# A change to a kernel

A Trainium2 kernel in raw Bass. Each change is traced through the code before it is run; then its result is given, and at the end why.

## The inputs

From the reference program:

~~~python
D_MODEL = 1024
BATCH = 1
SEQ = 2048
DEPTH = 1
HEAD_DIM = 64
MIX_WIDTH = D_MODEL
RWKV_WIDTH = MIX_WIDTH // 2
ATTN_WIDTH = MIX_WIDTH - RWKV_WIDTH
RWKV_HEADS = RWKV_WIDTH // HEAD_DIM
ATTN_Q_HEADS = ATTN_WIDTH // HEAD_DIM
ATTN_KV_HEADS = 2
ATTN_GROUP = ATTN_Q_HEADS // ATTN_KV_HEADS
DECAY_LORA = 64
ICLR_LORA = 64
GATE_LORA = 128
N_DIRS = 2
WINDOW = 128
BLOCK = 128
REL_BUCKETS = 32
REL_MAX_DIST = 128
D_FF = ((8 * D_MODEL // 3 + 127) // 128) * 128
CONV_WIDTH = 3
NORM_EPS = 1e-6
LNX_EPS = 64e-5
RWKV_SPLITS = [RWKV_WIDTH, 2 * RWKV_WIDTH, 3 * RWKV_WIDTH,
               3 * RWKV_WIDTH + DECAY_LORA, 3 * RWKV_WIDTH + DECAY_LORA + ICLR_LORA]
RWKV_COLS = 3 * RWKV_WIDTH + DECAY_LORA + ICLR_LORA + GATE_LORA
KV_COLS = ATTN_KV_HEADS * HEAD_DIM
ATTN_COLS = ATTN_WIDTH + 2 * KV_COLS
N_IN = RWKV_COLS + ATTN_COLS
kernel_name = "hybrid_rwkv7_swa_convglu_encoder"
_drawn_inputs = setup_inputs
def setup_inputs(seed: int = 0) -> dict:
    key = jax.random.key(seed)
    ks = jax.random.split(key, 26)
    L, C = DEPTH, RWKV_WIDTH
    nrm = lambda k, shape, s: jax.random.normal(k, shape, jnp.float32) * s
    return {
        "x": nrm(ks[0], (BATCH, SEQ, D_MODEL), 1.0),
        "g_mix": 1.0 + nrm(ks[1], (L, D_MODEL), 0.02),
        "w_in": nrm(ks[2], (L, D_MODEL, N_IN), D_MODEL ** -0.5),
        "mu_prev": jax.random.uniform(ks[3], (L, RWKV_COLS), jnp.float32, 0.0, 0.5),
        "mu_next": jax.random.uniform(ks[4], (L, RWKV_COLS), jnp.float32, 0.0, 0.5),
        "w0": jax.random.uniform(ks[5], (L, N_DIRS, C), jnp.float32, -6.5, -1.0),
        "w2": nrm(ks[6], (L, N_DIRS, DECAY_LORA, C), 0.1),
        "a0": nrm(ks[7], (L, N_DIRS, C), 0.3),
        "a2": nrm(ks[8], (L, N_DIRS, ICLR_LORA, C), 0.5 * ICLR_LORA ** -0.5),
        "g2": nrm(ks[9], (L, GATE_LORA, C), GATE_LORA ** -0.5),
        "k_k": 0.85 + nrm(ks[10], (L, C), 0.05),
        "k_a": 1.0 + nrm(ks[11], (L, C), 0.05),
        "r_k": nrm(ks[12], (L, RWKV_HEADS, HEAD_DIM), 0.1),
        "lnx_w": 1.0 + nrm(ks[13], (L, C), 0.02),
        "lnx_b": nrm(ks[14], (L, C), 0.01),
        "q_gain": 1.0 + nrm(ks[15], (L, HEAD_DIM), 0.02),
        "k_gain": 1.0 + nrm(ks[16], (L, HEAD_DIM), 0.02),
        "rel_bias": nrm(ks[17], (REL_BUCKETS, ATTN_Q_HEADS), 0.3),
        "sink": nrm(ks[18], (L, ATTN_Q_HEADS), 0.5),
        "w_out": nrm(ks[19], (L, MIX_WIDTH, D_MODEL), MIX_WIDTH ** -0.5),
        "g_ffn": 1.0 + nrm(ks[20], (L, D_MODEL), 0.02),
        "w_up": nrm(ks[21], (L, D_MODEL, 2 * D_FF), D_MODEL ** -0.5),
        "conv_w": nrm(ks[22], (L, CONV_WIDTH, 2 * D_FF), CONV_WIDTH ** -0.5),
        "conv_b": nrm(ks[23], (L, 2 * D_FF), 0.01),
        "w_down": nrm(ks[24], (L, D_FF, D_MODEL), D_FF ** -0.5),
    }
def setup_inputs(seed=0):
    import zlib
    import numpy as np
    out = dict(_drawn_inputs(seed))
    spreads = {}
    factors = {'g_mix': 3.504,
     'w2': 4.276,
     'lnx_w': 28.062,
     'lnx_b': 60.821,
     'q_gain': 8.0,
     'k_gain': 8.0,
     'rel_bias': 7.87,
     'sink': 8.0,
     'g_ffn': 12.647,
     'conv_b': 24.917}
    for name, (base, spread) in spreads.items():
        noise = np.random.default_rng([zlib.crc32(name.encode()), seed]).standard_normal(out[name].shape)
        drawn = base * np.exp(spread * noise) if base else spread * noise
        out[name] = __import__('jax').numpy.asarray(drawn.astype(out[name].dtype))
    for name, factor in factors.items():
        out[name] = (out[name] * factor).astype(out[name].dtype)
    return out
~~~

## The kernel

This version passes the check below. Parts that the changes do not touch are left out, as marked.

~~~python
from contextlib import ExitStack
import numpy as np
import concourse.bass as bass
from concourse import mybir
ALU = mybir.AluOpType
ACT = mybir.ActivationFunctionType
AX_X = mybir.AxisListType.X
F32 = mybir.dt.float32
F32R = mybir.dt.float32r
P = 128
T = 2048
DM = 1024
# ... lines 13 to 15 left out
HD = 64
# ... lines 17 to 20 left out
L = 64
NCH = T // L
# ... lines 23 to 32 left out
def columns_at(widths):
    at, out = 0, {}
    for name, n in widths.items():
        out[name] = (at, at + n)
        at += n
    return out, at
# ... lines 39 to 59 left out
def semaphores(nc, ctx, phase, names):
    return {n: ctx.enter_context(nc.semaphore(f"{phase}_{n}")) for n in names}
# ... lines 62 to 64 left out
def norm_programs(K, S, x, loaded, gain, sq, inv, scaled, p_ss, hi, lo):
    at = lambda t, k, n: t[:, k, n * NT:(n + 1) * NT]
    def act_program(act):
# ... lines 68 to 83 left out
        for n in range(TN):
            for k in range(KD):
# ... lines 86 to 91 left out
                K.nc.scalar.copy(at(hi, k, n), scaled[:, k % 2]).then_inc(S["high"], 1)
# ... lines 93 to 100 left out
    def dve_program(dve):
        def low(g):
            k, n = g % KD, g // KD
            dve.wait_ge(S["high"], g + 1)
            K.nc.vector.tensor_tensor(at(lo, k, n), scaled[:, k % 2], at(hi, k, n).bitcast(F32),
# ... lines 106 to 131 left out
        S = semaphores(nc, ctx, "start", ["const_in", "rb_in", "x_in0", "x_in1", "x_in2", "x_in3", "ones_set",
                                          "bias_row", "bias_copied", "bias_out"] + NORM_SEMAPHORES)
# ... lines 134 to 188 left out
def attn_project_block(nc, K):
    with ExitStack() as ctx:
        sb = lambda n, s, t=F32: ctx.enter_context(nc.sbuf_tensor("attn_project_" + n, s, t))
        ps = lambda n, s: ctx.enter_context(nc.psum_tensor("attn_project_" + n, s, F32))
        S = semaphores(nc, ctx, "attn_project", ["w_in", "w_hi", "w_lo", "projected", "squared", "copied",
                                                 "summed", "rooted", "inverted", "normed", "turned",
                                                 "v_copied"])
# ... lines 196 to 206 left out
        with nc.Block() as block:
# ... lines 208 to 214 left out
            def _(pe):
# ... lines 216 to 221 left out
                def turn_v(n):
# ... lines 223 to 225 left out
                    for t in range(NT // P):
                        mm = pe.transpose(p_v[:, n % 2, t], raw[:, n % 2, t * P:(t + 1) * P], K.const("ident"))
                    mm.then_inc(S["turned"], 1)
                for m in range(QK + 1):
                    for n in range(TN):
# ... lines 231 to 235 left out
                        toks = slice(n * NT, (n + 1) * NT)
                        for k in range(KD):
                            if n == 0:
                                pe.wait_ge(S["w_lo"], m * KD + k + 1)
                            mm = product(pe, p_proj[:, g % 2], w_hi[:, k], w_lo[:, k], K.h_hi[:, k, toks],
                                         K.h_lo[:, k, toks], k == 0, k == KD - 1)
                            if n == TN - 1 or k == KD - 1:
                                mm.then_inc(S["projected"], 1)
# ... lines 244 to 308 left out
def attention_block(nc, K):
    HH = AH // 2
    with ExitStack() as ctx:
        sb = lambda n, s: ctx.enter_context(nc.sbuf_tensor("attention_" + n, s, F32))
        ps = lambda n, s: ctx.enter_context(nc.psum_tensor("attention_" + n, s, F32))
        S = semaphores(nc, ctx, "attention", [
            "bias_in", "q_zeroed", "sink_neg", "scored", "biased", "max", "neg_max", "exped", "turned",
            "turned_copied", "weighed", "out_turned", "out_copied", "out_saved"]
            + [f"{n}{j}" for j in range(2) for n in ("q_staged", "sink_sub", "sink_exp", "den", "den_inv", "normed")])
# ... lines 318 to 345 left out
        with nc.Block() as block:
            @block.sync
            def _(sp):
                rows = K.bias_rows
                for h in range(AH):
                    src = bass.AP(rows.tensor, h * P * 512 + 127, [[511, P], [1, 3 * P]])
# ... lines 352 to 360 left out
            def _(pe):
# ... lines 362 to 369 left out
                def turn(b, h):
# ... lines 371 to 373 left out
                    for c in range(lo // P, hi // P):
                        mm = pe.transpose(p_t[:, h % 2, c * P:(c + 1) * P],
                                          s_sb[:, h % 4, c * P:(c + 1) * P], ident)
                    mm.then_inc(S["turned"], 1)
                def weigh(b, h):
# ... lines 379 to 383 left out
                    for c in range(lo // P, hi // P):
                        v = K.v_tok[:, bass.ds(b - 1 + c, 1), :].rearrange("p a d -> p (a d)")
                        mm = pe.matmul(p_o[:, j, h % HH, :], prob_t[:, h % 2, c, :], v,
                                       start=(c == lo // P), stop=(c == hi // P - 1))
                    mm.then_inc(S["weighed"], 1)
                def turn_out(b):
# ... lines 390 to 392 left out
                    for u in range(RU):
                        mm = pe.transpose(p_ot[:, u, :],
                                          o_sb[:, 2 * u:2 * u + 2, :].rearrange("p a d -> p (a d)"), ident)
                    mm.then_inc(S["out_turned"], 1)
# ... lines 397 to 408 left out
            def _(act):
                act.wait_ge(S["q_zeroed"], 1)
                def stage(b, j):
                    rows = slice(HD * j, HD * j + HD)
                    wait(act, "scored", b * AH - AH + HH * j + HH)
                    nc.scalar.activation(q_heads[rows, HH * j:HH * j + HH, :],
                                         K.qk[rows, 0:HH, bass.ds(b * P, P)], ACT.Copy,
# ... lines 416 to 422 left out
                def sink_exp(b, j):
                    half = slice(HH * j, HH * j + HH)
# ... lines 425 to 460 left out
            def _(dve):
# ... lines 462 to 465 left out
                def sink_sub(b, j):
                    half = slice(HH * j, HH * j + HH)
# ... lines 468 to 471 left out
                def norm(b, j):
                    half = slice(HH * j, HH * j + HH)
# ... lines 474 to 512 left out
def rwkv_project_block(nc, K):
    RKV = 3 * RU
    with ExitStack() as ctx:
        sb = lambda n, s, t=F32: ctx.enter_context(nc.sbuf_tensor("rwkv_project_" + n, s, t))
        S = semaphores(nc, ctx, "rwkv_project", ["padded", "keep_a", "keep_set", "w_in", "w_hi", "w_lo"]
                       + [f"{n}{b}" for b in range(2)
                          for n in ("projected", "copied", "mixed0", "mixed1", "mixed2", "stored")]
                       + ["lora_copied"])
# ... lines 521 to 526 left out
        p_proj = ctx.enter_context(nc.psum_tensor("p_rwkv", [P, 2, TN, NT], F32))
# ... lines 528 to 530 left out
        with nc.Block() as block:
# ... lines 532 to 558 left out
            def _(pe):
                def tile(g, b, first, last):
                    pe.wait_ge(S["w_lo"], g * 2 + b + 1)
                    for n in range(TN):
                        if not first:
                            pe.wait_ge(S[f"copied{b}"], (g - 1) * TN + n + 1)
                        toks = slice(n * NT, (n + 1) * NT)
                        for k in range(KD):
                            mm = product(pe, p_proj[:, b, n], w_hi[:, b, k], w_lo[:, b, k],
                                         K.h_hi[:, k, toks], K.h_lo[:, k, toks], k == 0, k == KD - 1)
                        mm.then_inc(S[f"projected{b}"], 1)
# ... lines 570 to 630 left out
def gates_block(nc, K):
    CN = NT // L
    with ExitStack() as ctx:
# ... lines 634 to 637 left out
        S = semaphores(nc, ctx, "gates", by_pe + by_act
                       + ["kk", "kn", "w_in", "k_in0", "k_in1", "saved0", "saved1"])
# ... lines 640 to 654 left out
        with nc.Block() as block:
# ... lines 656 to 678 left out
            def _(pe):
                prime(pe, [S["lora"], S["ss"]])
                pe.wait_ge(S["w_in"], 16)
                def body(n, b, i):
                    for u in range(RU):
# ... lines 684 to 688 left out
                        if u == 0:
                            done(pe, "sq", n)
                            free(pe, "log", n)
                            for v in range(RU):
                                mm = pe.matmul(p_ss[:, v], K.const("heads_ones"), sq[:, v], start=True,
                                               stop=True)
                            mm.then_inc(S["ss"], 1)
                over(pe, body)
            @block.scalar
            def _(act):
                act.dma_start(lora[:, :, :], K.d["lora"]).then_inc(S["w_in"], 16)
                act.sem_inc(S["sig"], 4)
                prime(act, [S[n] for n in by_act if n != "sig"])
                def body(n, b, i):
                    done(act, "kk", n)
                    free(act, "ss", n)
                    nc.scalar.activation(sq[:, :, :], kk[:, b], ACT.Square).then_inc(S["sq"], 1)
                    act.wait_ge(S[f"saved{b}"], i * 48 + 16)
                    for u in range(RU):
                        for j in range(4):
                            act.wait_ge(S["lora"], n * 4 * RU + u * 4 + j + 2)
                            to = out[:, b, :, RU * (j + j // 2) + u, :]
                            nc.scalar.activation(to, by_chunk(p_lora[:, j]), ACT.Sigmoid,
                                                 bias=K.vec("a0" if j % 2 else "w0",
                                                            (j // 2) * RU + u)).then_inc(S["sig"], 1)
                    act.preload_act_table_set("natural_log_exp_and_others")
                    done(act, "ss", n)
                    act.wait_ge(S["kn"], n + 2)
                    nc.scalar.activation(inv[:, :, :], p_ss[:, :, :], ACT.Ln, bias=K.vec("tiny")).then_inc(
                        S["log"], 1)
                    done(act, "log", n)
                    nc.scalar.activation(inv[:, :, :], inv[:, :, :], ACT.Exp, scale=-0.5).then_inc(
                        S["inv"], 1)
                over(act, body)
            @block.gpsimd
            def _(pool):
                prime(pool, [S["kk"]])
                def body(n, b, i):
                    pool.wait_ge(S[f"k_in{b}"], i * 16 + 16)
                    free(pool, "kn", n)
                    free(pool, "sq", n)
                    for u in range(RU):
                        op = nc.gpsimd.tensor_tensor(
                            by_chunk(kk[:, b, u]), keys[:, b, :, u, :],
                            K.vec("k_k", u).unsqueeze(2).to_broadcast([P, CN, L]), ALU.mult)
                    op.then_inc(S["kk"], 1)
                over(pool, body)
            @block.vector
            def _(dve):
                dve.sem_inc(S["kn"], 2)
                def body(n, b, i):
                    dve.wait_ge(S[f"saved{b}"], i * 48 + 16)
                    done(dve, "kk", n)
                    done(dve, "inv", n)
                    for u in range(RU):
                        op = nc.vector.tensor_tensor(out[:, b, :, 2 * RU + u, :], by_chunk(kk[:, b, u]),
                                                     by_chunk(inv[:, u]), ALU.mult)
                    op.then_inc(S["kn"], 1)
                over(dve, body)
        end_phase(nc, S)
def recurrence_block(nc, K):
    NL = len(LEVELS)
    ND = NL - 1
    NDT = NL - 2
    LAST = NCH - 1
    with ExitStack() as ctx:
        def sb(n, *s):
            return [ctx.enter_context(nc.sbuf_tensor(f"rec_{n}{d}", [P, *s], F32)) for d in range(2)]
        def sems(*names):
            return {n: [ctx.enter_context(nc.semaphore(f"rec_{n}{d}")) for d in range(2)] for n in names}
        dma = sems("rkv_in")
        by_pe = sems("ab", "ak", "a", "vbd", "bt", "kt", "p", "dm", "dtm", "x", "z", "u", "h", "y")
        by_dve = sems("scan", "a_t", "r_t", "b_bd", "k_bd", "dec_live", "rb", "d0", "d1", "rk", "akb", "bb",
                      "dt0", "dt1", "dup", "dtup", "uc", "h1", "h2", "y_add")
        by_act = sems("dec", "grow", "v_bd", "a_bd", "r_bd", "asb", "vb", "kb", "pb", "xs", "zs")
        by_pool = sems("b1", "t1", "t2", "kd", "ct")
        S = {**dma, **by_pe, **by_dve, **by_act, **by_pool}
        init = ctx.enter_context(nc.semaphore("rec_init"))
        INIT = 14 + 16
        rkv = sb("rkv", 3 * RU, L)
        gat = sb("gat", 3 * RU, L)
        csum = sb("csum", RU, L)
        dec = sb("dec", RU, L + 1)
        grow = sb("grow", RU, L)
        b1 = sb("b1", RU, L)
        kd = sb("kd", RU, L)
        ar = sb("ar", RU, 2 * L)
        a_bd = sb("a_bd", RU, P)
        b_bd = sb("b_bd", RU, P)
        k_bd = sb("k_bd", RU, P)
        v_bd = sb("v_bd", RU, P)
        r_bd = sb("r_bd", RU, P)
        dec_live = sb("dec_live", RU)
        a_low = sb("a_low", RU, P)
        rb_bd = sb("rb_bd", RU, P)
        rk_bd = sb("rk_bd", RU, P)
        ak_bd = sb("ak_bd", RU, P)
        D = sb("D", RU, P)
        DT = sb("DT", RU, P)
        ct = sb("ct", NL, RU, P)
        vtok_bd = sb("vtok_bd", RU, P)
        btok_bd = sb("btok_bd", RU, P)
        ktok_bd = sb("ktok_bd", RU, P)
        pb = sb("pb", RU, P)
        xs = sb("xs", RU, P)
        us = sb("us", RU, P)
        H = sb("H", RU, P)
        mask_at, mask_cols = columns_at(MASK_COLS)
        masks = ctx.enter_context(nc.sbuf_tensor("rec_masks", [P, mask_cols], F32))
        mask_of = lambda n: masks[:, mask_at[n][0]:mask_at[n][1]]
        one_less_ka = ctx.enter_context(nc.sbuf_tensor("rec_oka", [P, RU], F32))
        bank = [[ctx.enter_context(nc.psum_tensor(f"rec_bank{j}{d}", [P, RU, P], F32)) for j in range(4)]
                for d in range(2)]
        turn = lambda ap, d: ap[:, :, ::-1] if d else ap
        over_units = lambda m: m.unsqueeze(1).to_broadcast([P, RU, m.shape[-1]])
        over_time = lambda v: v.unsqueeze(2).to_broadcast([P, RU, L])
        twice = lambda x: x.unsqueeze(2).to_broadcast([P, RU, 2, L])
        blocks2 = lambda m: m.rearrange("p (a t) -> p a t", a=2).unsqueeze(1).to_broadcast([P, RU, 2, L])
        halves2 = lambda x: x.rearrange("p u (a t) -> p u a t", a=2)
        R_, K_, V_ = (slice(RU * j, RU * j + RU) for j in range(3))
        group = lambda d, name: slice(RU * (GATES.index(name) - 2 * d), RU * (GATES.index(name) - 2 * d) + RU)
        decay_of = lambda d: gat[d][:, group(d, f"decay{d}")]
        iclr_of = lambda d: gat[d][:, group(d, f"iclr{d}")]
        kk_of = lambda d: gat[d][:, group(d, "kk")]
        HALVES = [(slice(64 * h, 64 * h + 64), slice(64 * h, 64 * h + 64)) for h in range(2)]
        def tokens(c, d):
            if d == 0:
                return bass.ds(c * L, L)
            return bass.ds((NCH - 1 - c) * L if isinstance(c, int) else c * -L + (NCH - 1) * L, L)
        def done(eng, name, d, c, j=0, per=1):
            eng.wait_ge(S[name][d], c * per + j + 2)
        def free(eng, name, d, c, j=0, per=1):
            eng.wait_ge(S[name][d], c * per + j + 1)
        def start_transpose(eng, tt, d, c):
            done(eng, "asb", d, c)
            eng.wait_ge(S["dm"][d], c * ND + 1)
            tt(DT[d][:, :, :], a_low[d][:, :, :], over_units(mask_of("pair_low2")), ALU.mult).then_inc(
                S["dt0"][d], 1)
            done(eng, "dt0", d, c)
            tt(DT[d][:, :, :], DT[d][:, :, :], over_units(K.const("ident")), ALU.add).then_inc(
                S["dt1"][d], 1)
        def chunks(eng, prep0, main):
            prep0(0)
            with eng.Fori(0, LAST) as c:
                main(c, True)
            main(LAST, False)
        with nc.Block() as block:
            @block.sync
            def _(sp):
                rkv_dram = K.rkv.rearrange("c p m t -> p c (m t)")
                gat_dram = K.gates.rearrange("c p m t -> p c (m t)")
                def load(c):
                    for d in range(2):
                        for n in ("v_bd", "scan", "kd", "b1", "r_t", "a_t"):
                            free(sp, n, d, c)
                        at = c if d == 0 else (NCH - 1 - c if isinstance(c, int) else c * -1 + (NCH - 1))
                        sp.dma_start(rkv[d][:, :, :].rearrange("p m t -> p (m t)"),
                                     rkv_dram[:, bass.ds(at, 1), :]).then_inc(S["rkv_in"][d], 16)
                        sp.dma_start(gat[d][:, :, :].rearrange("p m t -> p (m t)"),
                                     gat_dram[:, bass.ds(at, 1), 2 * d * RU * L:(2 * d + 3) * RU * L]).then_inc(
                            S["rkv_in"][d], 16)
                sp.dma_start(masks[:, :], K.d["masks"]).then_inc(init, 16)
                load(0)
                with sp.Fori(0, LAST) as c:
                    load(c + 1)
            @block.tensor
            def _(pe):
                for n in by_pe:
# ... lines 857 to 865 stand in the diff
                        mm = pe.transpose(to[:, u], x[:, u], ident)
                    return mm
                def main(c, nxt):
                    for d in range(2):
                        B = bank[d]
                        done(pe, "a_bd", d, c)
                        done(pe, "b_bd", d, c)
                        free(pe, "xs", d, c)
                        each(B[3], a_bd[d], b_bd[d]).then_inc(S["a"][d], 1)
# ... lines 875 to 884 stand in the diff
                    for d in range(2):
                        done(pe, "rb", d, c)
                        done(pe, "d0", d, c)
                        turned(bank[d][1], b_bd[d]).then_inc(S["bt"][d], 1)
                        done(pe, "rk", d, c)
                        done(pe, "akb", d, c)
                        turned(bank[d][2], k_bd[d]).then_inc(S["kt"][d], 1)
                        done(pe, "ct", d, c, 0, NL)
                        done(pe, "d1", d, c)
                        done(pe, "vb", d, c)
                        each(bank[d][0], ct[d][:, 0], D[d]).then_inc(S["p"][d], 1)
                    for l in range(NL):
                        if l > 0:
                            for d in range(2):
                                done(pe, "ct", d, c, l, NL)
                                done(pe, "dup", d, c, l - 1, ND)
                                each(bank[d][0], ct[d][:, l], D[d]).then_inc(S["p"][d], 1)
                        if l == 1:
                            for d in range(2):
# ... lines 904 to 912 stand in the diff
                                done(pe, "xs", d, c)
                                done(pe, "dtup", d, c, NDT - 1, NDT)
                                each(bank[d][2], D[d], xs[d]).then_inc(S["z"][d], 1)
                            for d in range(2):
                                done(pe, "pb", d, c, l, NL)
                                done(pe, "zs", d, c)
                                each(bank[d][0], pb[d], xs[d]).then_inc(S["u"][d], 1)
                            break
                        for d in range(2):
                            done(pe, "pb", d, c, l, NL)
                            if l == 0:
                                done(pe, "dt1", d, c)
                                done(pe, "bb", d, c)
                            else:
                                done(pe, "dtup", d, c, l - 1, NDT)
                            each(bank[d][1], DT[d], pb[d]).then_inc(S["dm"][d], 1)
                        if l < NDT:
                            for d in range(2):
                                if l == 0:
                                    done(pe, "kb", d, c)
                                each(bank[d][2], pb[d], DT[d]).then_inc(S["dtm"][d], 1)
# ... lines 934 to 951 stand in the diff
                    prime(act, S[n])
                act.wait_ge(init, INIT)
                def spread(dst, src):
                    for rows, cols in HALVES:
                        op = nc.scalar.copy(dst[rows, :, cols], src[rows])
                    return op
                def prep_decays(c, d):
                    done(act, "scan", d, c)
                    for n in ("a_t", "r_t", "dec_live"):
                        free(act, n, d, c)
                    nc.scalar.activation(dec[d][:, :, 1:L + 1], csum[d][:, :, :], ACT.Exp,
                                         scale=-KAPPA).then_inc(S["dec"][d], 1)
                    for n in ("b_bd", "k_bd"):
                        free(act, n, d, c)
                    nc.scalar.activation(grow[d][:, :, :], csum[d][:, :, :], ACT.Exp,
                                         scale=KAPPA).then_inc(S["grow"][d], 1)
                def prep_values(c, d):
                    act.wait_ge(S["rkv_in"][d], c * 32 + 32)
                    free(act, "vbd", d, c)
                    spread(v_bd[d], turn(rkv[d][:, V_], d)).then_inc(S["v_bd"][d], 1)
                def prep_spread(c, d):
                    done(act, "a_t", d, c)
                    free(act, "x", d, c)
                    spread(a_bd[d], ar[d][:, :, 0:L]).then_inc(S["a_bd"][d], 1)
                    done(act, "r_t", d, c)
                    free(act, "y", d, c)
                    spread(r_bd[d], ar[d][:, :, L:2 * L]).then_inc(S["r_bd"][d], 1)
                def main(c, nxt):
                    for d in range(2):
                        done(act, "a", d, c)
                        free(act, "ct", d, c, 0, NL)
                        free(act, "dt0", d, c)
                        nc.scalar.copy(a_low[d][:, :, :], bank[d][3][:, :, :]).then_inc(S["asb"][d], 1)
                        done(act, "vbd", d, c)
                        free(act, "y", d, c)
                        nc.scalar.copy(vtok_bd[d][:, :, :], bank[d][0][:, :, :]).then_inc(S["vb"][d], 1)
                    for d in range(2):
                        done(act, "kt", d, c)
                        free(act, "h", d, c)
                        nc.scalar.copy(ktok_bd[d][:, :, :], bank[d][2][:, :, :]).then_inc(S["kb"][d], 1)
                    for l in range(NL):
                        for d in range(2):
                            done(act, "p", d, c, l, NL)
                            if l == 0:
                                free(act, "u", d, c)
                            else:
                                done(act, "dm", d, c, l - 1, ND)
                            if 1 <= l <= NDT:
                                done(act, "dtm", d, c, l - 1, NDT)
                            nc.scalar.copy(pb[d][:, :, :], bank[d][0][:, :, :]).then_inc(S["pb"][d], 1)
                        if l == 1:
                            for d in range(2):
                                done(act, "x", d, c)
                                free(act, "u", d, c)
                                free(act, "uc", d, c)
                                nc.scalar.copy(xs[d][:, :, :], bank[d][3][:, :, :]).then_inc(S["xs"][d], 1)
                        if nxt:
                            for d in range(2):
                                if l == 1:
                                    prep_decays(c + 1, d)
                                if l == 2:
                                    prep_values(c + 1, d)
                    for d in range(2):
                        done(act, "z", d, c)
                        nc.scalar.copy(xs[d][:, :, :], bank[d][2][:, :, :]).then_inc(S["zs"][d], 1)
                    for d in range(2):
                        if nxt:
                            prep_spread(c + 1, d)
                def prep0(c):
                    for f in (prep_decays, prep_values, prep_spread):
                        for d in range(2):
                            f(c, d)
                chunks(act, prep0, main)
            @block.gpsimd
            def _(pool):
                for n in by_pool:
                    prime(pool, S[n])
                nc.gpsimd.memset(K.y[:, :, :], 0.0).then_inc(init, 1)
                pool.wait_ge(init, INIT)
                tt = nc.gpsimd.tensor_tensor
                def prep_iclr(c, d):
                    pool.wait_ge(S["rkv_in"][d], c * 32 + 32)
                    free(pool, "b_bd", d, c)
                    icl = turn(iclr_of(d), d)
                    tt(b1[d][:, :, :], icl, turn(kk_of(d), d), ALU.mult).then_inc(S["b1"][d], 1)
                    free(pool, "k_bd", d, c)
                    tt(kd[d][:, :, :], icl, over_time(K.vec("k_a")), ALU.mult).then_inc(S["t1"][d], 1)
                    done(pool, "t1", d, c)
                    tt(kd[d][:, :, :], kd[d][:, :, :], over_time(one_less_ka[:, :]), ALU.add).then_inc(
                        S["t2"][d], 1)
                    done(pool, "t2", d, c)
                    tt(kd[d][:, :, :], kd[d][:, :, :], turn(rkv[d][:, K_], d), ALU.mult).then_inc(
                        S["kd"][d], 1)
                def main(c, nxt):
                    for l in range(NL):
                        mask = mask_of("level_masks")[:, l * P:(l + 1) * P]
                        for d in range(2):
                            if l == 0:
                                done(pool, "asb", d, c)
                                pool.wait_ge(S["p"][d], c * NL + 1)
                            tt(ct[d][:, l], a_low[d][:, :, :], over_units(mask), ALU.mult).then_inc(
                                S["ct"][d], 1)
                            if l == 0 and d == 0:
                                start_transpose(pool, tt, d, c)
                        if nxt and l == 2:
                            for d in range(2):
                                prep_iclr(c + 1, d)
                def prep0(c):
                    for d in range(2):
                        prep_iclr(c, d)
                chunks(pool, prep0, main)
            @block.vector
            def _(dve):
                for n in by_dve:
                    prime(dve, S[n])
                for d in range(2):
                    for t in (a_bd, b_bd, k_bd, v_bd, r_bd, H):
                        nc.vector.memset(t[d][:, :, :], 0.0).then_inc(init, 1)
                    nc.vector.memset(dec[d][:, :, 0:1], 1.0)
                nc.vector.tensor_scalar(one_less_ka[:, :], K.vec("k_a"), -1.0, 1.0, ALU.mult,
                                        ALU.add).then_inc(init, 1)
                dve.wait_ge(init, INIT)
                tt = nc.vector.tensor_tensor
                def prep_scan(c, d):
                    dve.wait_ge(S["rkv_in"][d], c * 32 + 32)
                    free(dve, "grow", d, c)
                    for u in range(RU):
                        x = decay_of(d)[:, u]
                        op = nc.vector.tensor_tensor_scan(csum[d][:, u], mask_of("ones_row"),
                                                          x[:, ::-1] if d else x, 0.0, ALU.mult, ALU.add)
                    op.then_inc(S["scan"][d], 1)
                def prep_scaled(c, d):
                    done(dve, "dec", d, c)
                    for n in ("ak", "a_bd", "r_bd"):
                        free(dve, n, d, c)
                    nc.vector.scalar_tensor_tensor(out=ar[d][:, :, 0:L], in0=turn(kk_of(d), d), scalar=-1.0,
                                                   in1=dec[d][:, :, 0:L], op0=ALU.mult,
                                                   op1=ALU.mult).then_inc(S["a_t"][d], 1)
                    tt(ar[d][:, :, L:2 * L], turn(rkv[d][:, R_], d), dec[d][:, :, 1:L + 1],
                       ALU.mult).then_inc(S["r_t"][d], 1)
                    for n in ("grow", "b1", "kd"):
                        done(dve, n, d, c)
                    free(dve, "bt", d, c)
                    for rows, cols in HALVES:
                        op = tt(b_bd[d][rows, :, cols], b1[d][rows], grow[d][rows], ALU.mult)
                    op.then_inc(S["b_bd"][d], 1)
                    free(dve, "kt", d, c)
                    for rows, cols in HALVES:
                        op = tt(k_bd[d][rows, :, cols], kd[d][rows], grow[d][rows], ALU.mult)
                    op.then_inc(S["k_bd"][d], 1)
                def main(c, nxt):
                    ident = over_units(K.const("ident"))
                    for d in range(2):
                        free(dve, "h2", d, c)
                        nc.vector.tensor_copy(dec_live[d][:, :], dec[d][:, :, L]).then_inc(
                            S["dec_live"][d], 1)
                    for d in range(2):
                        B1, B2 = bank[d][1], bank[d][2]
                        done(dve, "ab", d, c)
                        free(dve, "u", d, c)
                        tt(halves2(D[d]), twice(B1[:, :, 0:L]), blocks2(mask_of("pair_up2")),
                           ALU.mult).then_inc(S["d0"][d], 1)
                        done(dve, "d0", d, c)
                        tt(D[d][:, :, :], D[d][:, :, :], ident, ALU.add).then_inc(S["d1"][d], 1)
                        free(dve, "y", d, c)
                        tt(halves2(rb_bd[d]), twice(B1[:, :, L:]), blocks2(mask_of("incl2")),
                           ALU.mult).then_inc(S["rb"][d], 1)
                        done(dve, "ak", d, c)
                        tt(halves2(rk_bd[d]), twice(B2[:, :, L:]), blocks2(mask_of("incl2")),
                           ALU.mult).then_inc(S["rk"][d], 1)
                        free(dve, "x", d, c)
                        tt(halves2(ak_bd[d]), twice(B2[:, :, 0:L]), blocks2(mask_of("strict2")),
                           ALU.mult).then_inc(S["akb"][d], 1)
                        if d == 1:
                            start_transpose(dve, tt, d, c)
                    for d in range(2):
                        done(dve, "bt", d, c)
                        free(dve, "h", d, c)
                        nc.vector.tensor_copy(btok_bd[d][:, :, :], bank[d][1][:, :, :]).then_inc(
                            S["bb"][d], 1)
                    for l in range(ND):
                        for d in range(2):
                            done(dve, "dm", d, c, l, ND)
                            tt(D[d][:, :, :], bank[d][1][:, :, :], D[d][:, :, :], ALU.add).then_inc(
                                S["dup"][d], 1)
                        if l < NDT:
                            for d in range(2):
                                done(dve, "dtm", d, c, l, NDT)
                                tt(DT[d][:, :, :], bank[d][2][:, :, :], DT[d][:, :, :], ALU.add).then_inc(
                                    S["dtup"][d], 1)
                        if nxt:
# ... lines 1143 to 1147 left out
                    for d in range(2):
                        done(dve, "u", d, c)
                        free(dve, "y", d, c)
                        tt(us[d][:, :, :], bank[d][0][:, :, :], xs[d][:, :, :], ALU.add).then_inc(S["uc"][d], 1)
                    for d in range(2):
                        done(dve, "y", d, c)
                        to = K.y[:, :, tokens(c, d)]
                        done(dve, "h", d, c)
                        tt(H[d][:, :, :], bank[d][1][:, :, :], H[d][:, :, :], ALU.add).then_inc(
                            S["h1"][d], 1)
                        for rows, cols in HALVES:
                            op = tt(to[rows], turn(bank[d][2][rows, :, cols], d), to[rows], ALU.add)
# ... lines 1160 to 1162 left out
                        tt(H[d][:, :, :], H[d][:, :, :],
# ... lines 1164 to 1169 left out
                chunks(dve, prep0, main)
        end_phase(nc, {(n, d): s[d] for n, s in S.items() for d in range(2)} | {"i": init})
def finish_rwkv_block(nc, K):
    STEPS = TN * RU
    with ExitStack() as ctx:
        sb = lambda n, s: ctx.enter_context(nc.sbuf_tensor("finish_" + n, s, F32))
        ps = lambda n, s: ctx.enter_context(nc.psum_tensor("finish_" + n, s, F32))
        S = semaphores(nc, ctx, "finish", [
            "mean", "square_mean", "dot", "gate", "centred", "norm0", "key3", "bonus", "with_bonus", "done",
            "squared", "log", "inv", "norm1", "key1", "key0", "key2", "attn_in", "w_in", "rkv_in0",
            "rkv_in1", "rest"])
# ... lines 1181 to 1197 left out
        toks = lambda n: slice(n * NT, (n + 1) * NT)
        loaded = lambda eng, n: eng.wait_ge(S[f"rkv_in{n % 2}"], 48 * (n // 2 + 1))
        with nc.Block() as block:
            @block.sync
            def _(sp):
                for n in range(TN):
                    at = slice(n * (NT // L), (n + 1) * (NT // L))
                    for name in ("bonus", "key3", "key2", "key0"):
                        done(sp, name, (n - 1) * RU - 1)
                    sp.dma_start(rkv[:, n % 2].rearrange("p c m t -> p c (m t)"),
                                 K.rkv.rearrange("c p m t -> p c (m t)")[:, at, :]).then_inc(
                        S[f"rkv_in{n % 2}"], 16)
                    for d in range(2):
                        g = GATES.index(f"iclr{d}") * RU * L
                        sp.dma_start(icl[:, n % 2, d].rearrange("p c m t -> p c (m t)"),
                                     K.gates.rearrange("c p m t -> p c (m t)")[:, at, g:g + RU * L]).then_inc(
# ... lines 1214 to 1307 left out
def out_project_block(nc, K):
    MP = KD // 2
    with ExitStack() as ctx:
        sb = lambda n, s, t=F32: ctx.enter_context(nc.sbuf_tensor("out_" + n, s, t))
        S = semaphores(nc, ctx, "out", ["w_in0", "w_in1", "x_in", "w_hi", "w_lo", "mix_hi", "mix_lo",
                                        "summed", "added", "saved"])
# ... lines 1314 to 1319 left out
        p_o = ctx.enter_context(nc.psum_tensor("out_p", [P, 2, TN, NT], F32))
        mix = lambda k: K.y[:, k] if k < RU else K.attn[:, k - RU]
        steps = [(mp, k) for mp in range(MP) for k in range(KD)]
        with nc.Block() as block:
# ... lines 1324 to 1341 left out
            def _(pe):
                for g, (mp, k) in enumerate(steps):
# ... lines 1344 to 1346 left out
                    for i in range(2):
                        for n in range(TN):
                            if k == 0 and mp >= 1:
                                pe.wait_ge(S["added"], ((mp - 1) * 2 + i) * TN + n + 1)
                            toks = slice(n * NT, (n + 1) * NT)
# ... lines 1352 to 1364 left out
            def _(dve):
# ... lines 1366 to 1375 left out
                for g, (mp, k) in enumerate(steps):
                    if g + 1 < len(steps):
                        split(g + 1)
                    if k == KD - 1:
                        dve.wait_ge(S["x_in"], 16 * (mp + 1))
                        for i in range(2):
                            for n in range(TN):
                                dve.wait_ge(S["summed"], g * SUMS + i * TN + n + 1)
                                toks = slice(n * NT, (n + 1) * NT)
# ... lines 1385 to 1387 left out
def second_norm_block(nc, K):
    with ExitStack() as ctx:
        sb = lambda n, s: ctx.enter_context(nc.sbuf_tensor("norm2_" + n, s, F32))
        S = semaphores(nc, ctx, "norm2", NORM_SEMAPHORES)
        sq = sb("sq", [P, 2, NT])
        inv = sb("inv", [P, 2, NT])
        p_ss = ctx.enter_context(nc.psum_tensor("norm2_p", [P, 2, NT], F32))
# ... lines 1395 to 1407 left out
def up_block(nc, K):
    with ExitStack() as ctx:
# ... lines 1410 to 1413 left out
        S = semaphores(nc, ctx, "up", by_dve + by_act + by_pe + ["w_in", "w_hi", "w_lo", "padded", "saved"])
# ... lines 1415 to 1420 left out
        p_u = ctx.enter_context(nc.psum_tensor("up_p", [P, 2, TN, NT], F32))
# ... lines 1422 to 1428 left out
        with nc.Block() as block:
# ... lines 1430 to 1449 left out
            def _(pe):
                prime(pe, [S[n] for n in by_pe])
                def body(j, last):
                    for half, c in enumerate("gv"):
                        pe.wait_ge(S["w_lo"], j * 2 + half + 1)
                        for n in range(TN):
                            toks = slice(n * NT, (n + 1) * NT)
                            pe.wait_ge(S["copied_" + c], j * TN + n + 1)
                            for k in range(KD):
                                mm = product(pe, p_u[:, half, n], w_hi[:, half, k], w_lo[:, half, k],
                                             K.h_hi[:, k, toks], K.h_lo[:, k, toks], k == 0, k == KD - 1)
                            mm.then_inc(S["proj_" + c], 1)
# ... lines 1462 to 1523 left out
def down_block(nc, K):
    SLOTS = FT // 2
    with ExitStack() as ctx:
        sb = lambda n, s, t=F32: ctx.enter_context(nc.sbuf_tensor("down_" + n, s, t))
        S = semaphores(nc, ctx, "down", [f"w_in{k}" for k in range(FT)] + [f"act_in{k}" for k in range(SLOTS)]
                       + ["x_in", "w_hi", "w_lo", "act_hi", "act_lo", "summed", "added", "saved"])
# ... lines 1530 to 1532 left out
        at = sb("act", [P, SLOTS, NT])
# ... lines 1534 to 1545 left out
        with nc.Block() as block:
            @block.sync
            def _(sp):
                sp.sem_inc(S["saved"], 16)
                def load_act(first, k):
                    sp.dma_start(at[:, k % SLOTS], act_dram[:, k, bass.ds(first, NT)]).then_inc(
# ... lines 1552 to 1579 left out
            def _(pe):
                def body(n, last):
                    for k in range(FT):
# ... lines 1583 to 1585 left out
                        for m in range(KD):
                            if k == 0:
                                pe.wait_ge(S["added"], n * KD + m + 1)
                            cols = slice(m * P, (m + 1) * P)
                            product(pe, p_d[:, m], w_hi[:, b, cols], w_lo[:, b, cols], at_hi[:, b],
# ... lines 1591 to 1593 left out
            def _(act):
                act.sem_inc(S["summed"], 2 * KD)
                def split(n, k):
# ... lines 1597 to 1600 left out
                    nc.scalar.copy(at_hi[:, k % 2], at[:, k % SLOTS]).then_inc(S["act_hi"], 1)
# ... lines 1602 to 1609 left out
            def _(dve):
                dve.sem_inc(S["added"], KD)
                def split(n, k):
# ... lines 1613 to 1616 left out
                    nc.vector.tensor_tensor(at_lo[:, k % 2], at[:, k % SLOTS], at_hi[:, k % 2].bitcast(F32),
# ... lines 1618 to 1635 left out
def build(nc, d, out):
# ... lines 1637 to 1643 left out
    K.bias_rows = nc.dram_tensor("bias_rows", [AH, P, 512], F32, kind=d["_scratch"]).ap()
    K.rkv = nc.dram_tensor("rkv_chunks", [NCH, P, 3 * RU, L], F32, kind=d["_scratch"]).ap()
    K.gates = nc.dram_tensor("gate_chunks", [NCH, P, len(GATES) * RU, L], F32, kind=d["_scratch"]).ap()
# ... lines 1647 to 1657 left out
def phases(nc, K):
    hold = lambda n, s, t=F32, side="left": nc.sbuf_tensor(n, s, t, side=side)
    wide = [P, KD, T]
    right = ExitStack()
    with hold("h_hi", wide, F32R) as K.h_hi, hold("h_lo", wide, F32R) as K.h_lo:
# ... lines 1663 to 1670 left out
    with hold("y", [P, RU, T]) as K.y:
        recurrence_block(nc, K)
        with hold("attn", [P, RU, T]) as K.attn:
            finish_rwkv_block(nc, K)
            right.close()
            K.x2 = right.enter_context(hold("x2", wide, F32, "right"))
            out_project_block(nc, K)
    with hold("h2_hi", wide, F32R) as K.h_hi, hold("h2_lo", wide, F32R) as K.h_lo:
# ... lines 1679 to 1682 left out
def kernel(**inputs):
# ... lines 1684 to 1691 left out
    def tiles(w, cols):
        w = w[:, cols]
# ... lines 1694 to 1716 left out
    laid = dict(
# ... lines 1718 to 1720 left out
        w_attn=tiles(w_in, _np.concatenate([qk_cols, rcols + 640 + _np.arange(128)])), w_rwkv=tiles(w_in, slice(0, rcols)),
        rel_bias=g["rel_bias"], lora=lora, g2=g["g2"][0],
        w_out=tiles(g["w_out"][0], slice(None)),
        w_up=_np.stack([tiles(w_up[:, :FT * 128], slice(None)), tiles(w_up[:, FT * 128:], slice(None))],
# ... lines 1725 to 1736 left out
~~~

## The check

Each version is built for the chip and then run in the instruction-level simulator with its race detector on. The run must end, and the outputs must be finite and agree with the reference within bounds. A version can fail by a data race, a semaphore race, a deadlock, NaN or inf, wrong values, a read of memory that it has not written, or a refusal by the build. The simulator fills memory that was never written with NaN and refuses most reads of bytes that still belong to an earlier tile.

## Change 1, to the kernel above

~~~diff
--- before.py
+++ after.py
@@ -857,9 +857,14 @@
                     prime(pe, S[n])
                 pe.wait_ge(init, INIT)
                 ident = K.const("ident")
-                def each(to, lhs, rhs):
+                def head_pair(to, lhs, rhs, start, stop, wide=False):
+                    for rows, cols in HALVES:
+                        at = slice(0, P) if wide else cols
+                        mm = pe.matmul(to[rows, at], lhs[rows, cols], rhs[rows, at], start=start, stop=stop)
+                    return mm
+                def each(to, lhs, rhs, wide=False):
                     for u in range(RU):
-                        mm = pe.matmul(to[:, u], lhs[:, u], rhs[:, u], start=True, stop=True)
+                        mm = head_pair(to[:, u], lhs[:, u], rhs[:, u], True, True, wide)
                     return mm
                 def turned(to, x):
                     for u in range(RU):
@@ -875,10 +880,10 @@
                         for n in ("a_t", "r_t"):
                             done(pe, n, d, c)
                         free(pe, "h1", d, c)
-                        each(B[1], b_bd[d], ar[d]).then_inc(S["ab"][d], 1)
+                        each(B[1], b_bd[d], ar[d], wide=True).then_inc(S["ab"][d], 1)
                         done(pe, "k_bd", d, c)
                         free(pe, "y_add", d, c)
-                        each(B[2], k_bd[d], ar[d]).then_inc(S["ak"][d], 1)
+                        each(B[2], k_bd[d], ar[d], wide=True).then_inc(S["ak"][d], 1)
                         done(pe, "v_bd", d, c)
                         free(pe, "uc", d, c)
                         turned(B[0], v_bd[d]).then_inc(S["vbd"][d], 1)
@@ -904,9 +909,8 @@
                                 free(pe, "h2", d, c)
                                 done(pe, "asb", d, c)
                                 for u in range(RU):
-                                    pe.matmul(bank[d][3][:, u], a_bd[d][:, u], H[d][:, u], start=True, stop=False)
-                                    mm = pe.matmul(bank[d][3][:, u], ak_bd[d][:, u], vtok_bd[d][:, u],
-                                                   start=False, stop=True)
+                                    head_pair(bank[d][3][:, u], a_bd[d][:, u], H[d][:, u], True, False)
+                                    mm = head_pair(bank[d][3][:, u], ak_bd[d][:, u], vtok_bd[d][:, u], False, True)
                                 mm.then_inc(S["x"][d], 1)
                         if l == NL - 1:
                             for d in range(2):
@@ -934,18 +938,18 @@
                     for d in range(2):
                         done(pe, "uc", d, c)
                         for u in range(RU):
-                            pe.matmul(bank[d][1][:, u], btok_bd[d][:, u], us[d][:, u], start=True, stop=False)
-                            mm = pe.matmul(bank[d][1][:, u], ktok_bd[d][:, u], vtok_bd[d][:, u], start=False,
-                                           stop=True)
+                            head_pair(bank[d][1][:, u], btok_bd[d][:, u], us[d][:, u], True, False)
+                            mm = head_pair(bank[d][1][:, u], ktok_bd[d][:, u], vtok_bd[d][:, u], False, True)
                         mm.then_inc(S["h"][d], 1)
                         done(pe, "r_bd", d, c)
                         for u in range(RU):
                             to = bank[d][2][:, u]
-                            pe.matmul(to, H[d][:, u], r_bd[d][:, u], start=True, stop=False)
-                            pe.matmul(to, vtok_bd[d][:, u], rk_bd[d][:, u], start=False, stop=False)
-                            mm = pe.matmul(to, us[d][:, u], rb_bd[d][:, u], start=False, stop=True)
+                            head_pair(to, H[d][:, u], r_bd[d][:, u], True, False)
+                            head_pair(to, vtok_bd[d][:, u], rk_bd[d][:, u], False, False)
+                            mm = head_pair(to, us[d][:, u], rb_bd[d][:, u], False, True)
                         mm.then_inc(S["y"][d], 1)
-                chunks(pe, lambda c: None, main)
+                for c in range(NCH):
+                    main(c, c < LAST)
             @block.scalar
             def _(act):
                 for n in by_act:
~~~

### Trace

1. The hunks, in order.
 - Hunk 1: `each` now calls a new `head_pair`, which issues two matmuls over `HALVES`, with rows 0:64 or 64:128, stationary `lhs[rows, cols]`, and moving and output columns `cols`, or 0:128 when `wide`.
 - Hunk 2: `ab` into B[1] and `ak` into B[2] use `wide=True`.
 - Hunk 3: the `x` group in bank[d][3] becomes two `head_pair` calls per unit.
 - Hunk 4: the `h` group in bank[d][1] and the `y` group in bank[d][2] become `head_pair` calls. The PE loop becomes `for c in range(NCH): main(c, c < LAST)`.
 - No semaphore name, increment or wait is changed in the printed lines.

2. Operand legality. Half 1 has K=64 from SBUF partition 64 and M=64, with output from PSUM partition 64. These give row tile 64 and column tile 64. The Trainium skill's tensor engine page requires start partitions at 0/32/64/96 matching the operands, and 64 is one of them. The output free size is 64 or 128 fp32, inside one bank. All operands are F32 as before. No refusal is seen.

3. Is the arithmetic still right on the diagonal? Before, `a_bd`, `b_bd`, `k_bd`, `v_bd` and `r_bd` were block diagonal, because `spread` and the HALVES loops fill only [rows, :, cols] and the DVE memsets the rest to 0. The product of rows 0:64 with output partitions 0:64 therefore needs only `lhs[0:64, 0:64]`. For `ab`, `ar` is dense over 2L=128 columns, so `wide` writes all 128 columns on both partition halves. `ak` is the same. The diagonal blocks come out equal.

4. Accumulation bits. A bank tensor is [P, 4, 128] fp32, which is 2 KiB per partition, one whole bank. In `x` for u=0, half 0 with start=True clears the bits of quadrants 0 and 1, and half 1 clears quadrants 2 and 3. The next `head_pair` with start=False finds the bits set on its own columns and adds. For u=1 the start clears bits again, but u=0 is already finished. `y` has three pairs per unit, in the order True, False, False, all finished before the next unit. The zero region is bank × written quadrants, so the halves do not disturb each other.

5. Do the two row tiles collide in one bank? The tiles are (0,0) and (64,64), writing partitions 0–63 and 64–127 of one bank. The PSUM page quotes a guide that different row tiles may not access one bank at once, yet what it reports as measured is a collision on one bank × quadrant, and it says different column tiles may share a bank. Here both row and column tile differ and the quadrants are disjoint. A small risk remains, not a shown fault.

6. Completion. The increment sits on `mm`, the last half of the last unit. The tensor engine page says MATMULs start and complete in program order, so that increment covers the earlier halves. Consumers wait on the same counts as before.

7. Unrolled PE loop. The old `chunks` ran prep0, `Fori(0, LAST)` over c=0..30, then main(31). The new loop runs c=0..31 with integers. `done` gives c*per+j+2: for `ct` (per NL) at c=0, l=0 the value is 2, at c=15 it is 15·NL+2, and at c=31 it is 31·NL+2. These are the same numbers the register expression gave. `nxt` is True for 0..30. Each `then_inc` still fires once per trip. No wait was removed, and the PE prep0 was an empty lambda.

8. Which bytes are no longer written? A non-wide `each` now writes only [0:64, u, 0:64] and [64:128, u, 64:128]. Formerly the full 128×128 product put zeros in the off-diagonal blocks. The consumers still read entire banks, so each bank needs a writer of its off-diagonal part.

9. Bank 0: the first writer is `turned(B[0], v_bd[d])`, a transpose to `to[:, u]`, 128×128. Off-diagonals are written, as zeros. Then `p` and `u` write diagonals. `copy(vtok_bd, bank[d][0])`, `copy(pb, bank[d][0])` and the `us` addition read written bytes. Closed by the transpose.

10. Bank 1: wide `ab` writes every column, and `turned(bank[d][1], b_bd[d])` rewrites everything with zero off-diagonals. Later `dm` and `h` are diagonal only, and DVE reads of `bank[d][1][:, :, :]` find zeros outside. H's off-diagonals therefore stay 0.

11. Bank 2: wide `ak`, then `turned(bank[d][2], k_bd[d])`. `z` and `dtm` are diagonal only, so `copy(xs, bank[d][2])` is covered as well. `y` is read only by [rows, :, cols].

12. Bank 3: the printed writers are `each(B[3], a_bd[d], b_bd[d])`, not wide, and the two `head_pair` calls of `x`, not wide either. No transpose goes there. Columns 64:128 of partitions 0–63 and columns 0:64 of partitions 64–127 of each unit are never written.

13. Does any start-up code write them? INIT is 14+16: the DVE gives 6 memsets × 2 directions = 12 plus `one_less_ka` = 13, the Pool memset of `K.y` makes 14, and the masks DMA gives 16. The DVE memset list is `(a_bd, b_bd, k_bd, v_bd, r_bd, H)` and `dec`, all SBUF. GpSimd cannot reach PSUM. The PE primes its semaphores, waits on init and goes to main. Nothing fills bank 3.

14. Who reads them? At c=0, d=0, after `done(act, "a", 0, 0)` (value 2), `nc.scalar.copy(a_low[d][:, :, :], bank[d][3][:, :, :])` reads [128, 4, 128], the unwritten half included. At l=1, `copy(xs, bank[d][3])` does so again. The first read happens in the first chunk whatever the schedule.

15. Would the values matter? `ct` and `DT` take `a_low` times masks, and all later matmuls use diagonal blocks only, so garbage outside them does not reach `K.y`. The final numbers would be right if the read were let through. But the bytes are either never written or left by an earlier phase: `p_rwkv` [P, 2, TN, NT] in `rwkv_project_block` spans all eight banks. Leftover finite numbers would be harmless to the arithmetic. Yet a read through `rec_bank30` of bytes that the new tensor never wrote is just what the simulator refuses.

16. Weighing. Semaphores, accumulation, operand positions and diagonal values hold. The certain fault on every schedule is ScalarE's whole-bank read of bank 3 in chunk 0, with half its columns unwritten by this phase. The row-tile question is second and only possible. The forecast is a refused read of stale or unwritten PSUM. A pass would need the simulator to accept leftover bytes of an earlier phase.

Verdict before the run: it reads memory that it has not written, or goes out of bounds (chance of passing: 24 in 100).

### Result

The version read memory that it had not written, or went out of bounds.

~~~text
RuntimeError: Attempt to read data for psum tensor rec_bank30 (id: 16) accessed memory that's potentially conflicting with
  - gates_p_lora (line 635, 
~~~

## Trying a fix

Steps 12 and 14 found it: `rec_bank30` is bank 3 of direction 0, and its unwritten off-diagonal columns still belong to `gates_p_lora`, made at line 635 in `gates_block`; the message is cut there. A writer for those columns is needed; widening the `a` product supplies zeros every chunk.

~~~diff
--- before.py
+++ after.py
@@ -877,5 +877,5 @@
                         done(pe, "b_bd", d, c)
                         free(pe, "xs", d, c)
-                        each(B[3], a_bd[d], b_bd[d]).then_inc(S["a"][d], 1)
+                        each(B[3], a_bd[d], b_bd[d], wide=True).then_inc(S["a"][d], 1)
                         for n in ("a_t", "r_t"):
                             done(pe, n, d, c)
~~~

With `wide=True` each half multiplies by all 128 columns of `b_bd`, so bank 3 is fully written before the copies into `a_low` and `xs`; its off-diagonal blocks are zeros. Banks 0, 1 and 2 already have whole-width first writers. No count or allocation changes. What remains is a fault that the early stop hid, such as an objection to two row tiles in one bank or to the unrolled loop; a pass is likelier. Chance of passing: 85 in 100.

The patched version passed the check.

The run confirms that covering bank 3 ends the refusal; the patched version was not run on a chip. The patch cures the unwritten read: zeros from `b_bd` now fill the other blocks. It gives up the narrow columns of the `a` product, keeping its row split. The copies into `a_low` and `xs` could instead take only the diagonal blocks, with both destinations zeroed at the start; that form was not run.

## Why change 1 failed

The rule comes from the check: most reads of bytes still held by an earlier tile are refused. Before the change, full 128×128 products wrote zeros outside the diagonal.

Checker only, by the code: the leftovers can reach at most the off-diagonal parts of `a_low`, `ct`, `DT` and the first `xs`, where no matmul takes them. The `zs` copy overwrites `xs` before `us` is formed.

The trace in hindsight. Steps 12 to 14 decided it. The counts hold on recounting: 12 + 1 + 1 + 16 = 30 for `INIT`, and a first `a` wait of 2. Step 15 named `p_rwkv` as an earlier occupant; the message names a tensor of `gates_block`, which is printed after that phase.

The result settles the doubt of step 16, whether leftover bytes would be accepted. It does not settle step 5: row tiles 0 and 64 writing one bank. The patched version keeps that pattern, and a simulator pass says nothing of the chip. Steps 4, 14 and 15 take the values of `RU`, `TN` and `NT`, and step 15 the order of the phases, from left-out lines; the fault in bank 3 does not depend on those values.

To carry over. When full block-diagonal matmuls are narrowed to their diagonal blocks, list for each PSUM bank who still writes the off-diagonal part before any whole-bank instruction reads it. A bank without such a writer needs a transpose, a wide product or an explicit fill, or its readers must be narrowed to the blocks that are written.
